# A change to a kernel

A Trainium2 kernel in raw Bass. Each change is traced through the code before it is run; then its result is given, and at the end why.

## The inputs

From the reference program:

~~~python
D_MODEL = 1024
BATCH = 1
SEQ = 128
DEPTH = 2
DEC_BATCH = 1
DEC_SEQ = 256
PAST_LEN = 128
GRID_W = 64
N_EVEN = (DEPTH + 1) // 2
N_ODD = DEPTH // 2
EPS = 1e-6
GN_EPS = 64e-5
ROPE_BASE = 10000.0
Q_BLOCK = 128
H_A = 4
DK_A = 64
DV_A = 128
ALPHA_RANK = 16
GATE_NORM = 16.0
CHUNK = 64
H_B = 8
N_B = 64
W_LORA = 64
A_LORA = 64
G_LORA = 128
H_C = 8
Q_RANK = 256
KV_RANK = 128
NOPE_C = 64
ROPE_C = 32
DV_C = 64
H_D = 4
DH_D = 64
DV_D = 128
N_EXPERTS = 16
N_GROUPS = 4
EXPERTS_PER_GROUP = N_EXPERTS // N_GROUPS
TOP_K = 2
D_FF_EXPERT = 512
MIX_WIDTH = H_A * DV_A + H_B * N_B
EVEN_SPLITS = (H_A * DK_A, H_A * DK_A, H_A * DV_A, H_A * DV_A, 2 * ALPHA_RANK,
               H_B * N_B, H_B * N_B, H_B * N_B, 2 * W_LORA, 2 * A_LORA, G_LORA)
ODD_SPLITS = (Q_RANK, KV_RANK, ROPE_C, H_D * 2 * DH_D, H_D * 2 * DH_D, H_D * DV_D)
EVEN_COLS = sum(EVEN_SPLITS)
ODD_COLS = sum(ODD_SPLITS)
kernel_name = 'hybrid_diffusion_prefix_trunk_step'
~~~

The reference program's inputs, by name, type and shape:

~~~text
x_prompt: float32 [1, 128, 1024]
x_sample: float32 [1, 256, 1024]
state_gla: float32 [1, 1, 2, 4, 64, 128]
state_rwkv: float32 [1, 1, 2, 8, 64, 64]
cache_mla_ckv: float32 [1, 1, 128, 128]
cache_mla_krope: float32 [1, 1, 128, 32]
cache_diff_k: float32 [1, 1, 4, 2, 128, 64]
cache_diff_v: float32 [1, 1, 4, 128, 128]
c: float32 [1, 1024]
c_ctx: float32 [1024]
norm_g: float32 [2, 2, 1024]
w_mod: float32 [2, 1024, 6144]
b_mod: float32 [2, 6144]
ev_w_in: float32 [1, 1024, 3488]
gla_a_up: float32 [1, 2, 16, 256]
gla_a_b: float32 [1, 2, 256]
gla_o_g: float32 [1, 128]
rw_w0: float32 [1, 2, 512]
rw_w2: float32 [1, 2, 64, 512]
rw_a0: float32 [1, 2, 512]
rw_a2: float32 [1, 2, 64, 512]
rw_g2: float32 [1, 128, 512]
rw_kk: float32 [1, 512]
rw_ka: float32 [1, 512]
rw_rk: float32 [1, 8, 64]
rw_gn_g: float32 [1, 512]
rw_gn_b: float32 [1, 512]
ev_w_out: float32 [1, 1024, 1024]
od_w_in: float32 [1, 1024, 1952]
mla_qa_g: float32 [1, 256]
mla_q_up: float32 [1, 256, 768]
mla_kva_g: float32 [1, 128]
mla_kv_up: float32 [1, 128, 1024]
mla_qn_g: float32 [1, 96]
mla_kn_g: float32 [1, 96]
diff_qn_g: float32 [1, 64]
diff_kn_g: float32 [1, 64]
diff_lam: float32 [1, 4, 64]
diff_subln_g: float32 [1, 128]
od_w_out: float32 [1, 1024, 1024]
moe_w_router: float32 [1024, 16]
moe_b_router: float32 [16]
moe_w_gate: float32 [2, 16, 1024, 512]
moe_w_up: float32 [2, 16, 1024, 512]
moe_w_down: float32 [2, 16, 512, 1024]
~~~

## The kernel

This version passes the check below. Parts that the changes do not touch are left out, as marked.

~~~python
import math
from contextlib import ExitStack
import concourse.bass as bass
from concourse import mybir
F32 = mybir.dt.float32
I32 = mybir.dt.int32
ALU = mybir.AluOpType
ACT = mybir.ActivationFunctionType
AX = mybir.AxisListType
P = 128
D = 1024
KD = D // P
# ... lines 13 to 21 left out
CHUNK = KD * 512
EWL, EAA, EGL, EAL, EKB, ER, EQ, EK_, EVB, EV, EG, EVEN = 0, 128, 256, 384, 416, 928, 1440, 1696, 1952, 2464, 2976, 3488
# ... lines 24 to 69 left out
def bc(ap, axis, n):
    a = ap.unsqueeze(axis)
    shape = list(a.shape)
    shape[axis] = n
    return a.broadcast_to(shape)
def build(nc, io, known):
    seen = {}
    count = {"pe": 0, "act": 0, "dve": 0, "pool": 0}
    with ExitStack() as ctx:
# ... lines 79 to 81 left out
        def sem(name):
            if name not in sems:
                sems[name] = ctx.enter_context(nc.semaphore(name))
            return sems[name]
        for e in count:
            sem(e)
        def tick(engine, *name):
            count[engine] += 1
            if name:
                seen[name] = (engine, count[engine])
            return sem(engine), 1
        def when(*name):
            engine, value = known.get(name, ("pe", 1)) if known is not None else ("pe", 1)
            if known and name not in known:
                raise KeyError(name)
            return sem(engine), value
        def end(engine, stage):
            seen[("end", engine, stage)] = (engine, count[engine])
# ... lines 100 to 105 left out
        PB = ctx.enter_context(nc.psum_tensor("PB", [P, 8, 512], F32))
# ... lines 107 to 125 left out
        def C(name, lo=0, n=None):
            s, w = _C[name]
            return cst[:, s + lo:s + (w if n is None else lo + n)]
# ... lines 129 to 138 left out
        ident = C("ident")
        def carve(at):
            pos = [at]
# ... lines 142 to 148 left out
        E = take(2 * EVEN).rearrange("p (t n) -> p t n", t=2)
# ... lines 150 to 159 left out
        G4 = take(4 * 512).rearrange("p (h n) -> p h n", h=4)
        TQ = take(4 * 512)
        TT = TQ.rearrange("p (j a n) -> p j a n", j=4, a=4)
        RH, UU, WW = [TQ[:, 512 * n:512 * n + 512].rearrange("p (h n) -> p h n", h=8) for n in range(3)]
        X8 = take(512).rearrange("p (h n) -> p h n", h=8)
        XT8 = take(512).rearrange("p (h n) -> p h n", h=8)
        T18 = take(512).rearrange("p (h n) -> p h n", h=8)
        LJ8 = take(512).rearrange("p (h n) -> p h n", h=8)
        QT, MT, SM = X8, LJ8, T18
# ... lines 169 to 176 left out
        stg = G4[:, 0, :].rearrange("p (h n) -> p h n", h=8)
        def place(h):
            return 4 * (h // 4) + 2 * (h % 2) + h // 2 % 2
        TURN = (0, 1, 4, 5)
        BIAS = [(33, 65), (64, 34)]
        spare = ring[:, 2 * CHUNK:3 * CHUNK]
        LA = spare[:, 0:1024].rearrange("p (t n) -> p t n", t=2)
        tg = spare[:, 1024:1792].rearrange("p (a n) -> p a n", a=3)
        GT = spare[:, 1792:2304].rearrange("p (a h n) -> p a h n", a=2, h=4)
# ... lines 186 to 191 stand in the diff
        order = [(0, 2, 1), (0, 1, 2)]
        take = carve(0)
        O = take(3 * ODD).rearrange("p (t n) -> p t n", t=3)
        rowsO = take(NROW_O)
        cdk = take(512).rearrange("p (m n) -> p m n", m=8)
        cdv = take(512).rearrange("p (h n) -> p h n", h=4)
# ... lines 198 to 255 left out
        for g in range(2):
            for n in range(7):
                stream += [("mix", MIX_EIN + n, ("ein", g, n))]
                if g:
                    stream += [("mod", ln, ("modr", *ln)) for ln in mods_chunk.get(n - 1, ())]
            stream += [("mod", ln, ("modr", *ln)) for at, ln in mods_unit.items() if at[0] == g]
# ... lines 262 to 265 left out
        stream += [("mod", ln, ("modr", *ln)) for ln in mods_units.values()]
# ... lines 267 to 297 left out
        for l in range(2):
            lead = {(0, 0): -16, (1, 2): 16}
            bases = [[16 * LOADS[PLACE[b][m]] * l + lead.get((b, m), 0) for m in range(3)] for b in range(2)]
# ... lines 301 to 308 left out
        def _(sp):
# ... lines 310 to 319 left out
            def weights(l, m, e, place, landed):
                sp.dma_start(wplace[place], io["w_moe"][l][m][bass.ds(e, 1)].rearrange("e p n -> (e p) n")).then_inc(landed, 16)
# ... lines 322 to 332 left out
            def expert(at):
                return nc.sync.value_load(xtab[0:1, at], min_val=0, max_val=NE - 1)
            def experts(l):
# ... lines 336 to 358 left out
                e3, e4 = expert(slice(3, 4)), expert(slice(4, 5))
# ... lines 360 to 373 left out
                e13, e14, e15 = [expert(slice(n, n + 1)) for n in range(NE - 3, NE)]
# ... lines 375 to 381 left out
                with sp.If(n_extra > 0):
                    X = extra_loop[l]
                    sp.wait_ge(*steps_of(L, "gu", None, NE - 1))
                    sp.wait_ge(*steps_of(L, "dn", None, NE - 1))
                    with sp.Fori(0, NX) as i:
                        e = nc.sync.value_load(xtab[0:1, bass.ds(i + NE, 1)], min_val=0, max_val=NE - 1)
                        for m in range(3):
                            sp.wait_ge(*steps_of(X, ("ga", "gu", "dn")[m], i, -1))
                            weights(l, m, e, PLACE[0][m], X["land"][0][m])
                        sp.wait_ge(*steps_of(X, "xT_p", i, -1))
                        sp.dma_start(xb[0:CAP, 0, :], Xd[bass.ds(i * CAP + XROW, CAP), :]).then_inc(X["rows"][0][0], 16)
                    sp.wait_ge(*steps_of(X, "gu", None, NX - 1))
                    sp.wait_ge(*steps_of(X, "dn", None, NX - 1))
# ... lines 395 to 417 left out
        def _(pool):
# ... lines 419 to 433 left out
            dma(g2w, io["rw_g2"], "ld_gain")
            dma(rw_gains, io["rows_gain"][0:1024].partition_broadcast(P), "ld_gain")
            dma(gla_gain, io["rows_gain"][1024:1152].partition_broadcast(P), "ld_gain")
            dma(brout[:, :], io["b_router"].partition_broadcast(P), "ld_router")
            dma(wrout[:, :], io["w_router"], "ld_router")
            def mul(out, a, b, *name):
# ... lines 440 to 459 stand in the diff
                mul(tg[:, 1, :], tg[:, 1, :], E[:, i, EK_:EK_ + 256], "gqk", g, n)
                mul(tg[:, 2, :], tg[:, 2, :], E[:, i, EK_:EK_ + 256], "gend", g, n)
            def gla_kept(g, n, d, step):
                c = (step, 1 - step)[d]
                if step:
# ... lines 465 to 470 left out
                mul(kept, SG[:, d, :, :], bc(dec, 2, 128), "kept", g, n, step)
            def prep(g, n, a, name, i):
                pool.wait_ge(*when(name, g, n))
                k = tok[n % 2]
                rows = kkn[:, i, :] if a == 0 else E[:, i, ER:ER + 512]
                mul(k[:, a, :], k[:, a, :], rows, "tok" + name, g, n)
            def all_units(g):
                for n, (i, d) in enumerate(units[g]):
                    lvl = C("lvl0") if d == 0 else C("lvl1")
                    more = n + 1 < len(units[g])
# ... lines 481 to 486 stand in the diff
                            gla_kept(g, n, d, 0)
                        if v == 4 and more:
                            prep(g, n + 1, 0, "e_exc", units[g][n + 1][0])
                        if v == 5 and more:
                            prep(g, n + 1, 1, "e_inc", units[g][n + 1][0])
# ... lines 492 to 558 left out
        def _(pe):
            reader = [None] * 8
            def claim(b, *name):
                if reader[b] is not None:
                    pe.wait_ge(*when(*reader[b]))
                reader[b] = name
            def mm(out, lhsT, rhs, start=True, stop=True, **k):
                return nc.tensor.matmul(out, lhsT, rhs, start=start, stop=stop, **k)
            def tp(out, in_, n=P):
                return nc.tensor.transpose(out, in_, ident[0:n, 0:n])
# ... lines 569 to 580 left out
            def mod_columns(l, n, bank, b, at=0):
                pe.wait_ge(*when("mrow", l, n))
                if at == 0:
                    claim(bank, "modT", l, n)
                reader[bank] = ("modT", l, n)
                for j in range(4):
                    ins = mm(PB[:, bank, at + 2 * j:at + 2 * j + 2], mrow[:, b, 128 * j:128 * j + 128], C("fold"))
                ins.then_inc(*tick("pe", "modp", l, n))
            def spread_gates(l, s, ns=range(4)):
                for n in ns:
# ... lines 591 to 593 left out
                    mm(PB[:, bank, :], C("ones"), diag[s][:, n, :]).then_inc(*tick("pe", "spread", l, s, n))
# ... lines 595 to 601 left out
            def in_projection():
                norm(1, 0, (0,))
                for n in range(4):
# ... lines 605 to 624 left out
                    seen[("oin", n)] = ("pe", count["pe"])
# ... lines 626 to 631 left out
            def out_projection(l):
                pe.wait_ge(sem("ld_router"), 32)
                w = [chunk_landed("outp", l, n) for n in range(2)]
                for j, t in enumerate(order[l]):
                    for b in range(2):
                        pe.wait_ge(*when("mT", l, t, b))
                    for n in range(2):
# ... lines 639 to 643 left out
                        seen[("outp", l, n)] = ("pe", count["pe"])
# ... lines 645 to 673 left out
            def project(name, tiles, chunks, width, after=None):
                bank = 0
                for n in range(chunks):
# ... lines 677 to 685 left out
                    seen[(*name, n)] = ("pe", count["pe"])
                    if after:
                        after(n)
            def lora_T(g, i):
                pe.wait_ge(*when("lora", g, i))
                claim(6 + i, "loT", g, i)
                for j, (c0, n) in enumerate([(EWL, 128), (EAA, 128), (EGL, 128), (EAL, 32)]):
                    ins = tp(PB[0:n, 6 + i, 128 * j:128 * j + 128], E[:, i, c0:c0 + n])
# ... lines 694 to 700 left out
            def gla_sums(g, n):
                i, d = units[g][n]
                inc, rest = (C("le"), C("gt")) if d == 0 else (C("ge"), C("lt"))
# ... lines 704 to 708 left out
            def totals(g, n):
                i, d = units[g][n]
                la, lw = LA[:, i, 256 * d:256 * d + 256], tmpE[0]
                pe.wait_ge(*when("la", g, i))
                claim(1, "e_wc", g, n)
                for h in range(8):
                    both(lambda c, r: mm(PB[64 - 64 * c:128 - 64 * c, 1, 16 + h:17 + h], lw[r, 64 * h:64 * h + 64], C("ones")[r, 0:1]))
                for h in range(4):
# ... lines 717 to 736 stand in the diff
                if step == 0:
                    pe.wait_ge(*when("gend", g, n))
                claim(7, "gS", g, n, step)
                for h in range(4):
                    for e in range(2):
                        ins = mm(PB[64 * e:64 * e + 64, 7, 128 * h:128 * h + 128], tg[r, 2, 64 * h:64 * h + 64],
                                 E[r, i, EV + 128 * h:EV + 128 * h + 128])
                ins.then_inc(*tick("pe", "gu", g, n, step))
# ... lines 745 to 757 stand in the diff
                ins.then_inc(*tick("pe", "gr", g, n, step))
            def both(op):
                for c in range(2):
                    ins = op(c, slice(64 * c, 64 * c + 64))
                return ins
            def prep(g, n, part, banks):
                i, d = units[g][n]
                u = (g, n)
                inc, exc = (C("le"), C("lt")) if d == 0 else (C("ge"), C("gt"))
                if part == 0:
# ... lines 768 to 770 left out
                    rows = [slice(64 * d, 64 * d + 64), slice(64 - 64 * d, 128 - 64 * d)]
                    for m, bank in enumerate(banks):
                        row = BIAS[d][m]
                        mm(PB[:, bank, :], ident[rows[m], row:row + 1].broadcast_to([64, P]), aup[rows[m], :], True, False)
# ... lines 775 to 784 left out
            def turns(g, n):
                k = tok[n % 2]
                pe.wait_ge(*when("tokm", g, n))
                pe.wait_ge(*when("toke_exc", g, n))
                pe.wait_ge(*when("toke_inc", g, n))
                for j in range(4):
                    claim(TURN[j], "TT", g, n, j)
                    for a in range(4):
# ... lines 793 to 803 stand in the diff
                    for jj in range(2):
                        T = TT[:, 2 * q + jj, :, :]
                        for a in range(2):
                            for b in range(2):
                                k = slice(64 * b, 64 * b + 64)
                                ins = both(lambda c, r: mm(PB[r, first + b, 256 * jj + 128 * a:256 * jj + 128 * a + 128],
                                                           T[k, 2 + a, r], T[k, 0:2, r]))
                    ins.then_inc(*tick("pe", "gram", g, n, q))
# ... lines 812 to 828 stand in the diff
                at = 256 * (h // 2 % 2) + 128 * a + 64 * ar
# ... lines 830 to 865 stand in the diff
                    between(2 * v - 2)
                    for q in range(2):
                        pe.wait_ge(*when("T1", g, n, q, v))
# ... lines 869 to 877 stand in the diff
                k = tok[n % 2]
                for q in range(2):
                    pe.wait_ge(*when("XT", g, n, q, 5))
                    claim(q, "W", g, n, q)
                    for m in range(4):
                        h = 4 * q + 2 * (m % 2) + m // 2
                        ins = both(lambda c, r: mm(PB[r, q, 64 * m:64 * m + 64], XT8[r, 4 * q + m, :],
# ... lines 885 to 888 left out
                    product(4 + q, 0, q, XT8, RH).then_inc(*tick("pe", "uu", g, n, q))
                claim(2, "S", g, n, 1)
                claim(3, "Y", g, n)
                for h in range(8):
                    both(lambda c, r: mm(PB[64 - 64 * c:128 - 64 * c, 2, 64 * h:64 * h + 64], k[r, 3, 64 * h:64 * h + 64],
                                         values(i, h)[r, :], h == 0, False, skip_group_check=True))
                    both(lambda c, r: mm(PB[r, 3, 64 * h:64 * h + 64], masked(h, 1, 1)[r, :], values(i, h)[r, :], h == 0, False,
                                         skip_group_check=True))
                gla_add(g, n, 1)
                claim(0, "QT", g, n)
                for h in range(8):
                    both(lambda c, r: mm(PB[r, 0, 64 * h:64 * h + 64], k[r, 1, 64 * h:64 * h + 64], ident[r, r], h == 0, False,
                                         skip_group_check=True))
                gla_read(g, n, 1)
                claim(1, "MT", g, n)
                for q in range(2):
                    pe.wait_ge(*when("W", g, n, q))
                    for h in range(4 * q, 4 * q + 4):
                        both(lambda c, r: mm(PB[r, 1, 64 * h:64 * h + 64], WW[r, place(h), :], k[r, 2, 64 * h:64 * h + 64]))
                        ins = both(lambda c, r: mm(PB[r, 0, 64 * h:64 * h + 64], WW[r, place(h), :], masked(h, 0, 1)[r, :], False,
                                                   h == 7, skip_group_check=True))
                ins.then_inc(*tick("pe", "maps", g, n))
                for q in range(2):
                    pe.wait_ge(*when("U", g, n, q))
                    for h in range(4 * q, 4 * q + 4):
                        both(lambda c, r: mm(PB[64 - 64 * c:128 - 64 * c, 2, 64 * h:64 * h + 64], k[r, 2, 64 * h:64 * h + 64],
                                             UU[r, place(h), :], False, False, skip_group_check=True))
                        both(lambda c, r: mm(PB[r, 3, 64 * h:64 * h + 64], masked(h, 0, 1)[r, :], UU[r, place(h), :], False, False,
                                             skip_group_check=True))
            def chain(g, n, step):
                i, d = units[g][n]
                c = (step, 1 - step)[d]
                r = slice(64 * c, 64 * c + 64)
# ... lines 922 to 927 left out
                for h in range(8):
                    new = mm(PB[64 - 64 * c:128 - 64 * c, 2, 64 * h:64 * h + 64], MT[r, h, :], state[r, h, :], False, h == 7,
                             skip_group_check=True)
                    out = mm(PB[r, 3, 64 * h:64 * h + 64], QT[r, h, :], state[r, h, :], False, h == 7, skip_group_check=True)
                new.then_inc(*tick("pe", "ms", g, n, step))
                out.then_inc(*tick("pe", "yy", g, n, step))
            def states_T(name, src):
                claim(0, name)
                for h in range(8):
                    ins = both(lambda d, r: mm(PB[r, 0, 64 * h:64 * h + 64], src[r, h, :], ident[r, r]))
# ... lines 938 to 951 left out
            def router(l):
# ... lines 953 to 960 left out
                claim(3, "place", l)
# ... lines 962 to 1029 left out
            def down(L, i, c, b, cap):
# ... lines 1031 to 1035 left out
                for h in range(2):
                    lo, hi = (slice(FS * h, FS * h + FS), slice(YS + 128 * h, YS + 128 * h + 128)) if cap == CAP else \
                        (slice(256 * h, 256 * h + 256), slice(512 + 256 * h, 768 + 256 * h))
                    for k in range(KF):
                        at = cap * k if cap == CAP else 128 * (k % 2) + 64 * (k // 2)
                        ins = strips(6 + h, hidT[:, b, at:at + cap], cap, w[:, k, :], lo, hi, k == 0, k == KF - 1)
                ins.then_inc(L["S"]["dn"], 1)
            def experts(l):
# ... lines 1044 to 1073 left out
                with pe.If(n_extra > 0):
                    X = extra_loop[l]
# ... lines 1076 to 1101 left out
            def heads_up(n):
# ... lines 1103 to 1112 left out
                ins.then_inc(*tick("pe", "up", n))
# ... lines 1114 to 1128 left out
            def attend():
# ... lines 1130 to 1154 left out
                def values(u):
                    vs = operands(u)[2]
                    pe.wait_ge(*when("probT", u))
                    claim(4 + u % 2, "ov", u)
                    w = 64 if units[u][1] < 8 else 128
                    for k, v in enumerate(vs):
                        ins = mm(PB[:, 4 + u % 2, 0:w], probT[:, u % 2, k, :], v, k == 0, k == len(vs) - 1)
                    ins.then_inc(*tick("pe", "pv", u))
# ... lines 1163 to 1303 left out
        def _(act):
            def step(ins, *name):
                ins.then_inc(*tick("act", *name))
                act.wait_ge(sem("act"), count["act"])
            def fn(out, in_, f, *name, **k):
                step(nc.scalar.activation(out, in_, f, **k), *name)
# ... lines 1310 to 1324 left out
            def square(l, s, t, *ready):
                act.wait_ge(*when(*ready))
# ... lines 1327 to 1362 left out
            def heads_raw(n):
                kind, j = head_items[n]
                act.wait_ge(*when("up", n))
# ... lines 1366 to 1380 left out
            def oin_copy(p):
# ... lines 1382 to 1384 left out
                fn(O[:, t, 512 * n:512 * n + ncol], PB[:, p % 4, 0:ncol], ACT.Copy, "oin", "evac", n, t)
# ... lines 1386 to 1389 left out
            def heads_out(n):
                kind, j = head_items[n]
                dst = hTv if kind == "q" else kT
                for b in range(2):
                    act.wait_ge(*when("heads_p", n, b))
                    fn(dst[0:96, 4 * b:4 * b + 4, 128 * j:128 * j + 128],
                       PB[0:96, 4 + b, :].rearrange("p (k n) -> p k n", k=4), ACT.Copy, "headsT", n, b)
            def pair_out(out, t, b):
                act.wait_ge(*when(out + "_p", t))
                dst = dqT if out == "dqT" else dkT
                fn(dst[:, :, 128 * t:128 * t + 128], PB[:, b, :].rearrange("p (k n) -> p k n", k=4), ACT.Copy, out, t)
# ... lines 1401 to 1432 left out
            def mod_row(l, n, bank, b):
                act.wait_ge(*when("modr", l, n))
                fn(mrow[:, b, :], PB[:, bank, :], ACT.Copy, "mrow", l, n)
# ... lines 1436 to 1442 left out
            def gla_sums(g, n):
# ... lines 1444 to 1447 left out
                fn(tg[:, 0, :], PB[:, 7, 0:256], ACT.Exp, scale=s, bias=C("bias", 7, 1))
                fn(tg[:, 1, :], PB[:, 7, 0:256], ACT.Exp, scale=-s)
                fn(tg[:, 2, :], PB[:, 7, 256:512], ACT.Exp, "g_exp", g, n, scale=s)
            def totals(g, n):
# ... lines 1452 to 1457 left out
                fn(small[:, 32:40], PB[:, 1, 16:24], ACT.Exp, "e_wc", g, n, scale=-RW / 2, bias=C("bias", 6, 1))
            def gla_turn(g, n):
                act.wait_ge(*when("gT", g, n))
                if n:
                    act.wait_ge(*when("gr", g, n - 1, 1))
                fn(GT.rearrange("p a h n -> p (a h n)"), PB[:, 7, :], ACT.Copy, "GT", g, n)
            def prep(g, n, part, banks):
# ... lines 1465 to 1474 left out
                elif part == 1:
# ... lines 1476 to 1478 left out
                    fn(k[:, 0, :], PB[:, banks[0], :], ACT.Exp, "e_exc", *u, scale=-RW / 2, bias=C("bias", 3 * d, 1))
                    act.wait_ge(*when("sum_inc", *u))
                    fn(k[:, 1, :], PB[:, banks[1], :], ACT.Exp, "e_inc", *u, scale=-RW / 2, bias=C("bias", 3 * d + 2, 1))
                else:
                    act.wait_ge(*when("rates", *u))
                    fn(tmpE[1], PB[:, banks[1], :], ACT.Exp, "e_dec", *u, scale=RW / 2, bias=C("bias", 3 * d + 1, 1))
            def turns(g, n):
                for j in (0, 2):
                    act.wait_ge(*when("tT", g, n, j))
                    fn(TT[:, j, :, :].rearrange("p a n -> p (a n)"), PB[:, TURN[j], :], ACT.Copy, "TT", g, n, j)
# ... lines 1489 to 1494 stand in the diff
                        act.wait_ge(*when("t1", g, n, q, v))
                        fn(set_of(T18, q), PB[:, q, 0:256], ACT.Copy, "T1", g, n, q, v)
                    if v == 1:
                        act.wait_ge(*when("rh", g, n))
                        fn(RH.rearrange("p h n -> p (h n)"), PB[:, 2, :], ACT.Copy, "RH", g, n, scale=-1.0)
# ... lines 1500 to 1503 left out
                    if v == 3:
                        gla_turn(g, n)
# ... lines 1506 to 1514 left out
            def chain_out(g, n):
                act.wait_ge(*when("yy", g, n, 1))
                fn(yR[:, units[g][n][0], :], PB[:, 3, :], ACT.Copy, "Y", g, n)
            def solve(g, n, first):
                for q in range(2):
                    act.wait_ge(*when("ww", g, n, q))
                    fn(set_of(WW, q), PB[:, q, 0:256], ACT.Copy, "W", g, n, q, scale=-1.0)
                if first[n]:
                    act.wait_ge(*when("gr", g, n, 1))
                    fn(oG[:, units[g][n][0], :], PB[:, 6, :], ACT.Copy, "gout", g, n)
                act.wait_ge(*when("maps", g, n))
                fn(QT.rearrange("p h n -> p (h n)"), PB[:, 0, :], ACT.Copy, "QT", g, n)
# ... lines 1527 to 1530 left out
            def silu_gate(g, i):
                fn(E[:, i, EG:EG + 512], E[:, i, EG:EG + 512], ACT.Silu, "siluG", g, i)
            def rows_copy(L, i, c, b):
                act.wait_ge(*steps_of(L, "xT_p", i, c))
                act.wait_ge(*steps_of(L, "gu", i, c - L["k"]))
                nc.scalar.activation(xT[:, b, 0:4 * CAP], PB[:, 0, 0:4 * CAP], ACT.Copy).then_inc(L["S"]["xT_a"], 1)
# ... lines 1537 to 1541 left out
            def store(L, i, c, b, row, cap):
# ... lines 1543 to 1545 left out
                nc.scalar.activation(yb[:, b, 0:n], PB[:, 6, 0:n], ACT.Copy).then_inc(L["S"]["y_a"], 1)
# ... lines 1547 to 1557 left out
            def experts(l):
                L = base_loop[l]
                rows_copy(L, None, 0, 0)
                nc.scalar.activation(xT[:, 0, 4 * CAP:8 * CAP], PB[:, 1, 0:4 * CAP], ACT.Copy).then_inc(L["S"]["xT_v"], 1)
# ... lines 1562 to 1569 left out
                for c in (FULL - 1, FULL):
                    rows_copy(L, None, c + 1, (c + 1) % 2)
                    store(L, None, c - 1, (c - 1) % 2, slice((c - 1) * CAP, c * CAP), CAP)
# ... lines 1573 to 1578 left out
                for n in (NE - 2, NE - 1):
                    store(L, None, n, n % 2, slice(n * SMALL + FULL * GRP, (n + 1) * SMALL + FULL * GRP), SMALL)
                n_extra = nc.scalar.value_load(xtab[0:1, 31:32], min_val=0, max_val=NX)
                with act.If(n_extra > 0):
                    X = extra_loop[l]
                    for b in range(2):
                        act.wait_ge(*stores_of(L, y_st[b], L["stores"][1], None, NE - 2 + b))
                    with act.Fori(0, NX) as i:
                        rows_copy(X, i, 0, 0)
                        silu(X, i, 0, 0, CAP)
                        store(X, i, 0, 0, bass.ds(i * CAP + XROW, CAP), CAP)
                    act.wait_ge(*stores_of(X, X["stores"][0][0], X["stores"][1], None, NX - 1))
                for b in range(2):
                    act.wait_ge(*stores_of(L, y_st[b], L["stores"][1], None, NE - 2 + b))
                fn(small[:, 254:255], small[:, 75:76], ACT.Copy, "y_all", l)
# ... lines 1594 to 1596 left out
            def chosen(l, t):
                act.wait_ge(sem(f"combined{t}"), 32 * (l + 1))
                fn(yg[:, t, :], yg[:, t, :], ACT.Copy, "chosen0", l, t, scale=gatek[:, t:t + 1])
# ... lines 1600 to 1724 left out
        def _(dve):
            V = nc.vector
            def step(ins, *name):
                ins.then_inc(*tick("dve", *name))
                dve.wait_ge(sem("dve"), count["dve"])
            def tt(out, a, b, op, *name):
                step(V.tensor_tensor(out, a, b, op), *name)
# ... lines 1732 to 1754 left out
            def diagonals(l, s):
                for n in range(4):
                    col = modTv[:, l, 24 * s + 16 + 4 * (n % 2):24 * s + 20 + 4 * (n % 2), n // 2]
                    tt(diag[s][:, n, :].rearrange("p (j n) -> p j n", j=4), bc(ident, 1, 4), bc(col, 2, P), ALU.mult,
# ... lines 1759 to 1806 left out
            def keys(g, i):
                kk, tmp = kkn[:, i, :], T18.rearrange("p h n -> p (h n)")
                tt(kk, E[:, i, EKB:EKB + 512], R(rowsE, "rw_kk"), ALU.mult)
# ... lines 1810 to 1813 left out
            def bonus(g, i):
                tmp = T18.rearrange("p h n -> p (h n)")
                tt(tmp, E[:, i, ER:ER + 512], E[:, i, EKB:EKB + 512], ALU.mult)
                tt(tmp, tmp, R(rowsE, "rw_rk"), ALU.mult)
                red(bon[:, i, :], h8(tmp))
            def gla_rates(g, i):
                dve.wait_ge(*when("ln", g, i))
                stt(LA[:, i, :], PB[:, 6 + i, :], 0.0, zab[:, i, :], ALU.min, ALU.subtract, "la", g, i)
            def gla_att(g, n):
                tri = C("tri0" if units[g][n][1] == 0 else "tri1", 64, 64)
                dve.wait_ge(*when("gA", g, n))
                tt(att, PB[:, 6, 0:256].rearrange("p (h n) -> p h n", h=4), bc(tri, 1, 4), ALU.mult, "gatt", g, n)
# ... lines 1826 to 1834 left out
            def gla_out(g, n):
                i = units[g][n][0]
                dve.wait_ge(*when("gr", g, n, 1))
                tt(oG[:, i, :], oG[:, i, :], PB[:, 6, :], ALU.add, "gout", g, n)
            def prep(g, n, part):
                i, d = units[g][n]
                u, k = (g, n), tok[n % 2]
                if part == 0:
                    dve.wait_ge(*when("aa", *u))
                    if n > 1:
                        dve.wait_ge(*when("ms", g, n - 2, 0))
                    stt(k[:, 2, :], tmpE[1], 1.0, kkn[:, i, :], ALU.add, ALU.mult)
                elif part == 1:
                    stt(k[:, 3, :], tmpE[1], -1.0, R(rowsE, "rw_ka"), ALU.add, ALU.mult, "rates", *u)
                elif part == 2:
                    stt(k[:, 3, :], k[:, 3, :], 2.0, E[:, i, EKB:EKB + 512], ALU.add, ALU.mult)
                elif part == 3:
# ... lines 1852 to 1854 left out
                else:
                    dve.wait_ge(*when("e_exc", *u))
                    tt(k[:, 0, :], k[:, 0, :], kkn[:, i, :], ALU.mult, "toke_exc", *u)
                    dve.wait_ge(*when("e_inc", *u))
                    tt(k[:, 1, :], k[:, 1, :], E[:, i, ER:ER + 512], ALU.mult, "toke_inc", *u)
            def turns(g, n):
                for j in (1, 3):
                    dve.wait_ge(*when("tT", g, n, j))
                    cp(TT[:, j, :, :].rearrange("p a n -> p (a n)"), PB[:, TURN[j], :], "TT", g, n, j)
# ... lines 1864 to 1869 stand in the diff
                    for b in range(2):
# ... lines 1871 to 1892 stand in the diff
                    if v == 1:
                        mod_chunk(*mods_unit[g, n], 6)
                    if v > 2 and not last:
                        prep(g, n + 1, v - 3)
                    if g and last:
# ... lines 1898 to 1908 left out
            def solve(g, n, first):
# ... lines 1910 to 1916 left out
                tt(MT, bc(C("eye"), 1, 8), PB[:, 1, :].rearrange("p (h n) -> p h n", h=8), ALU.add, "MT", g, n)
            def chain(g, n, step, first):
                i, d = units[g][n]
                c = (step, 1 - step)[d]
                r = slice(64 - 64 * c, 128 - 64 * c)
                new = SM if step == 0 else SR
                wc = small[:, 32:40]
                dve.wait_ge(*when("ms", g, n, step))
# ... lines 1925 to 1933 left out
            def gla_gated(g, i):
# ... lines 1935 to 1941 left out
                tt(o, o, E[:, i, EG:EG + 512], ALU.mult)
            def rwkv_centered(g, i, tmp):
# ... lines 1944 to 1946 left out
                tt(h8(y), h8(y), bc(small[:, 8:16], 2, 64), ALU.subtract)
# ... lines 1948 to 1950 left out
            def rwkv_scaled(g, i, tmp):
                y = yR[:, i, :]
                tt(h8(tmp), h8(E[:, i, EVB:EVB + 512]), bc(bon[:, i, :], 2, 64), ALU.mult)
# ... lines 1954 to 1999 left out
            def route(l):
                at = [0]
# ... lines 2002 to 2038 left out
                place = v16(PB[:, 3, 0:48])
# ... lines 2040 to 2092 left out
                V.tensor_copy(xT[:, b, 4 * CAP:8 * CAP], PB[:, 1, 0:4 * CAP]).then_inc(L["S"]["xT_v"], 1)
# ... lines 2094 to 2098 left out
                V.tensor_tensor(hid[:, b, 0:n], sil[:, b, 0:n], PB[:, 4 + b, 0:n], ALU.mult).then_inc(L["S"]["hid"], 1)
# ... lines 2100 to 2102 left out
                V.tensor_copy(hidT[:, b, 0:KF * cap], PB[:, 0, 0:KF * cap]).then_inc(L["S"]["hT_v"], 1)
# ... lines 2104 to 2107 left out
                V.tensor_copy(yb[:, b, n:2 * n], PB[:, 7, 0:n]).then_inc(L["S"]["y_v"], 1)
            def experts(l):
# ... lines 2110 to 2135 left out
                with dve.If(n_extra > 0):
                    X = extra_loop[l]
# ... lines 2138 to 2560 left out
~~~

## The check

Each version is built for the chip and then run in the instruction-level simulator with its race detector on. The run must end, and the outputs must be finite and agree with the reference within bounds. A version can fail by a data race, a semaphore race, a deadlock, NaN or inf, wrong values, a read of memory that it has not written, or a refusal by the build. The simulator fills memory that was never written with NaN and refuses most reads of bytes that still belong to an earlier tile.

## Change 1, to the kernel above

~~~diff
--- before.py
+++ after.py
@@ -186,6 +186,9 @@
         att = spare[:, 2304:2560].rearrange("p (h n) -> p h n", h=4)
         kept = spare[:, 2560:3072].rearrange("p (h n) -> p h n", h=4)
         zab = spare[:, 3072:4096].rearrange("p (t n) -> p t n", t=2)
+        GF = spare[:, 3072:3584].rearrange("p (b q j n) -> p b q j n", b=2, q=2, j=2)
+        def far(c):
+            return slice(64 - 64 * c, 128 - 64 * c)
         xn = tokm.rearrange("p (b c) n -> p b (c n)", b=2)
         gated = G4[:, 0, :]
         sqb = arena[:, 22352:22352 + D]
@@ -440,20 +443,22 @@
                 nc.gpsimd.tensor_tensor(out, a, b, ALU.mult).then_inc(*tick("pool", *name))
             def level_blocks(g, n, q, v, lvl):
                 w = (g, n, q)
-                bab = G4[:, 2 * q:2 * q + 2, :].rearrange("p b (j n) -> p b j n", j=2)[:, :, :, 0:64]
                 m4 = slice(4 * q, 4 * q + 4)
-                pool.wait_ge(*when("G", *w))
                 if v > 1:
                     pool.wait_ge(*when("t1", *w, v - 1))
-                elif n:
-                    pool.wait_ge(*when("ms", g, n - 1, 1))
-                mul(LJ8[:, m4, :].rearrange("p (b j) n -> p b j n", b=2), bab,
+                else:
+                    pool.wait_ge(*when("GF", g, n))
+                    if n:
+                        pool.wait_ge(*when("ms", g, n - 1, 1))
+                mul(LJ8[:, m4, :].rearrange("p (b j) n -> p b j n", b=2), GF[:, :, q, :, :],
                     bc(bc(lvl[:, 64 * v:64 * v + 64], 1, 2), 1, 2), "LJ", *w, v)
-                if v == 1:
-                    XT = XT8[:, m4, :]
-                    mul(XT.rearrange("p (b j) n -> p b j n", b=2), bab, bc(bc(lvl[:, 0:64], 1, 2), 1, 2))
-                    pool.wait_ge(sem("pool"), count["pool"])
-                    nc.gpsimd.tensor_tensor(XT, bc(C("eye"), 1, 4), XT, ALU.subtract).then_inc(*tick("pool", "XT", *w, 0))
+            def first_blocks(g, n, q, lvl):
+                w, XT = (g, n, q), XT8[:, 4 * q:4 * q + 4, :]
+                bab = G4[:, 2 * q:2 * q + 2, :].rearrange("p b (j n) -> p b j n", j=2)[:, :, :, 0:64]
+                pool.wait_ge(*when("G", *w))
+                mul(XT.rearrange("p (b j) n -> p b j n", b=2), bab, bc(bc(lvl[:, 0:64], 1, 2), 1, 2))
+                pool.wait_ge(sem("pool"), count["pool"])
+                nc.gpsimd.tensor_tensor(XT, bc(C("eye"), 1, 4), XT, ALU.subtract).then_inc(*tick("pool", "XT", *w, 0))
             def gla_rows(g, n, i):
                 pool.wait_ge(*when("g_exp", g, n))
                 mul(tg[:, 0, :], tg[:, 0, :], E[:, i, EQ:EQ + 256])
@@ -481,6 +486,9 @@
                     for v in range(1, 6):
                         for q in range(2):
                             level_blocks(g, n, q, v, lvl)
+                        if v == 1:
+                            for q in range(2):
+                                first_blocks(g, n, q, lvl)
                         if v == 2:
                             gla_rows(g, n, i)
                         if v == 3:
@@ -717,20 +725,14 @@
                     for e in range(2):
                         ins = mm(PB[64 * e:64 * e + 64, 1, 2 * h:2 * h + 2], la[:, 64 * h:64 * h + 64], C("half"))
                 ins.then_inc(*tick("pe", "totals", g, n))
-            def gla_turn(g, n):
-                pe.wait_ge(*when("gqk", g, n))
-                claim(7, "GT", g, n)
-                for a in range(2):
-                    for h in range(4):
-                        ins = both(lambda c, r: mm(PB[r, 7, 256 * a + 64 * h:256 * a + 64 * h + 64], tg[r, a, 64 * h:64 * h + 64],
-                                                   ident[r, r]))
-                ins.then_inc(*tick("pe", "gT", g, n))
-            def gla_att(g, n):
-                pe.wait_ge(*when("GT", g, n))
-                claim(6, "gatt", g, n)
-                for h in range(4):
-                    ins = both(lambda c, r: mm(PB[r, 6, 64 * h:64 * h + 64], GT[r, 1, h, :], GT[r, 0, h, :]))
-                ins.then_inc(*tick("pe", "gA", g, n))
+            def gla_turn(a, h):
+                return both(lambda c, r: mm(PB[r, 7, 256 * a + 64 * h:256 * a + 64 * h + 64], tg[r, a, 64 * h:64 * h + 64],
+                                            ident[r, r]))
+            def gla_att(h):
+                return both(lambda c, r: mm(PB[r, 6, 64 * h:64 * h + 64], GT[r, 1, h, :], GT[r, 0, h, :]))
+            def gla_values(i, h):
+                both(lambda c, r: mm(PB[r, 6, 128 * h:128 * h + 128], att[r, h, :], E[r, i, EV + 128 * h:EV + 128 * h + 128],
+                                     h == 0, False, skip_group_check=True))
             def gla_add(g, n, step):
                 i, d = units[g][n]
                 r = slice(64, 128) if (step, 1 - step)[d] else slice(0, 64)
@@ -745,13 +747,7 @@
             def gla_read(g, n, step):
                 i, d = units[g][n]
                 r = slice(64, 128) if (step, 1 - step)[d] else slice(0, 64)
-                if step == 0:
-                    pe.wait_ge(*when("gatt", g, n))
-                    claim(6, "gout", g, n)
-                    for h in range(4):
-                        both(lambda c, r: mm(PB[r, 6, 128 * h:128 * h + 128], att[r, h, :], E[r, i, EV + 128 * h:EV + 128 * h + 128],
-                                             h == 0, False, skip_group_check=True))
-                else:
+                if step:
                     pe.wait_ge(*when("gS", g, n, 0))
                 for h in range(4):
                     ins = mm(PB[r, 6, 128 * h:128 * h + 128], GT[r, 0, h, :], SG[r, d, h, :], False, h == 3, skip_group_check=True)
@@ -793,11 +789,10 @@
                         ins = tp(PB[:, TURN[j], 128 * a:128 * a + 128], k[:, a, 128 * j:128 * j + 128])
                     ins.then_inc(*tick("pe", "tT", g, n, j))
             def gram(g, n):
+                for j in range(4):
+                    pe.wait_ge(*when("TT", g, n, j))
+                gram_low(g, n)
                 for q in range(2):
-                    for j in (2 * q, 2 * q + 1):
-                        pe.wait_ge(*when("TT", g, n, j))
-                    if q:
-                        gram_low(g, n)
                     first = (6, 4)[q]
                     for b in range(2):
                         claim(first + b, "G", g, n, q)
@@ -812,17 +807,39 @@
             def gram_low(g, n):
                 for b in range(2):
                     claim(2 + b, "L0", g, n, 1)
+                    claim(b, "GF", g, n)
                 for j in range(4):
                     T = TT[:, j, :, :]
                     for b in range(2):
                         k = slice(64 * b, 64 * b + 64)
-                        ins = both(lambda c, r: mm(PB[r, 2 + b, 64 * j:64 * j + 64], T[k, 0, r], T[k, 2, r]))
+                        ins = both(lambda c, r: mm(PB[far(c), 2 + b, 64 * j:64 * j + 64], T[k, 0, r], T[k, 2, r]))
                 ins.then_inc(*tick("pe", "gramL", g, n))
+                for j in range(4):
+                    T = TT[:, j, :, :]
+                    for b in range(2):
+                        k = slice(64 * b, 64 * b + 64)
+                        ins = both(lambda c, r: mm(PB[far(c), b, 64 * j:64 * j + 64], T[k, 2, r], T[k, 0, r]))
+                ins.then_inc(*tick("pe", "gramF", g, n))
             def product(bank, at, q, left, right):
                 for m in range(4):
                     ins = both(lambda c, r: mm(PB[r, bank, at + 64 * m:at + 64 * m + 64], left[r, 4 * q + m, :],
                                                right[r, 4 * q + m, :]))
                 return ins
+            def level_first(q, beside):
+                for m in range(4):
+                    if beside:
+                        beside(q, m)
+                    ins = both(lambda c, r: mm(PB[r, q, 64 * m:64 * m + 64], LJ8[far(c), 4 * q + m, :], X8[far(c), 4 * q + m, :]))
+                return ins
+            def level_second(q, v, *w):
+                for m in range(4):
+                    at = 4 * q + m
+                    if v < 5:
+                        low = both(lambda c, r: mm(PB[far(c), q, 256 + 64 * m:320 + 64 * m], XT8[r, at, :], T18[r, at, :]))
+                    up = both(lambda c, r: mm(PB[r, 4 + q, 64 * m:64 * m + 64], T18[r, at, :], XT8[r, at, :]))
+                if v < 5:
+                    low.then_inc(*tick("pe", "dx", *w, q, v))
+                up.then_inc(*tick("pe", "dxt", *w, q, v))
             def values(i, h):
                 return E[:, i, EVB + 64 * h:EVB + 64 * h + 64]
             def masked(h, a, ar):
@@ -830,36 +847,58 @@
                 return G4[:, 2 * (h // 4) + h % 2, at:at + 64]
             def levels(g, n, last):
                 i, d = units[g][n]
-                def between(q):
+                def rh_beside(q, m):
+                    h = 4 * q + 2 * (m % 2) + m // 2
+                    ins = both(lambda c, r: mm(PB[r, 2, 64 * (4 * q + m):64 * (4 * q + m) + 64], masked(h, 1, 0)[r, :], values(i, h)[r, :]))
+                    if (q, m) == (1, 3):
+                        ins.then_inc(*tick("pe", "rh", g, n))
+                def turn_beside(q, m):
+                    ins = gla_turn(q, m)
+                    if (q, m) == (1, 3):
+                        ins.then_inc(*tick("pe", "gT", g, n))
+                def att_beside(q, m):
                     if q == 0:
+                        ins = gla_att(m)
+                        if m == 3:
+                            ins.then_inc(*tick("pe", "gA", g, n))
+                def values_beside(q, m):
+                    if m % 2 == 0:
+                        gla_values(i, 2 * q + m // 2)
+                def ready(v):
+                    if v == 1:
                         for p in range(2):
                             pe.wait_ge(*when("G", g, n, p))
                         claim(2, "RH", g, n)
-                        for h in range(8):
-                            ins = both(lambda c, r: mm(PB[r, 2, 64 * place(h):64 * place(h) + 64], masked(h, 1, 0)[r, :],
-                                                       values(i, h)[r, :]))
-                        ins.then_inc(*tick("pe", "rh", g, n))
+                    if v == 3:
+                        pe.wait_ge(*when("gqk", g, n))
+                        claim(7, "GT", g, n)
+                    if v == 4:
+                        pe.wait_ge(*when("GT", g, n))
+                        claim(6, "gatt", g, n)
+                    if v == 5:
+                        pe.wait_ge(*when("gatt", g, n))
+                        claim(6, "gout", g, n)
+                beside = {1: rh_beside, 3: turn_beside, 4: att_beside, 5: values_beside}
+                def between(q):
                     if q == 1 and not last:
                         prep(g, n + 1, 0, (2, 3))
                     if q == 2:
                         mod_columns(*mods_unit[g, n], 6, 0)
-                    if q == 3:
-                        gla_turn(g, n)
                     if q == 5:
-                        gla_att(g, n)
                         gla_add(g, n, 0)
                         if not last:
                             prep(g, n + 1, 1, (2, 3))
-                    if q == 7:
+                    if q == 8:
                         gla_read(g, n, 0)
                 totals(g, n)
                 mod_rows(*mods_unit[g, n], 0, 6)
                 for v in range(1, 6):
+                    ready(v)
                     for q in range(2):
                         pe.wait_ge(*when("X", g, n, q, v - 1))
                         pe.wait_ge(*when("LJ", g, n, q, v))
                         claim(q, "T1", g, n, q, v)
-                        product(q, 0, q, LJ8, X8).then_inc(*tick("pe", "t1", g, n, q, v))
+                        level_first(q, beside.get(v)).then_inc(*tick("pe", "t1", g, n, q, v))
                         if (v, q) == (1, 0):
                             mod_rows(*mods_unit[g, n], 1, 6)
                             gla_sums(g, n)
@@ -869,9 +908,8 @@
                         pe.wait_ge(*when("XT", g, n, q, v - 1))
                         if v < 5:
                             claim(q, "X", g, n, q, v)
-                            product(q, 256, q, XT8, T18).then_inc(*tick("pe", "dx", g, n, q, v))
                         claim(4 + q, "XT", g, n, q, v)
-                        product(4 + q, 0, q, T18, XT8).then_inc(*tick("pe", "dxt", g, n, q, v))
+                        level_second(q, v, g, n)
                     between(2 * v - 1)
             def solve(g, n):
                 i, d = units[g][n]
@@ -1489,6 +1527,8 @@
             def set_of(ap, q):
                 return ap[:, 4 * q:4 * q + 4, :].rearrange("p h n -> p (h n)")
             def levels(g, n, last):
+                act.wait_ge(*when("gramF", g, n))
+                fn(GF.rearrange("p b q j n -> p b (q j n)"), PB[:, 0:2, 0:256], ACT.Copy, "GF", g, n)
                 totals(g, n)
                 for v in range(1, 6):
                     for q in range(2):
@@ -1864,6 +1904,13 @@
             def gram(g, n):
                 d = units[g][n][1]
                 tri, lvl_t = (C("tri0"), C("lvl1")) if d == 0 else (C("tri1"), C("lvl0"))
+                dve.wait_ge(*when("gramL", g, n))
+                for q in range(2):
+                    X = X8[:, 4 * q:4 * q + 4, :]
+                    tt(X.rearrange("p (b j) n -> p b j n", b=2),
+                       PB[:, 2:4, 128 * q:128 * q + 128].rearrange("p b (j n) -> p b j n", j=2),
+                       bc(bc(lvl_t[:, 0:64], 1, 2), 1, 2), ALU.mult, "L0", g, n, q)
+                    tt(X, bc(C("eye"), 1, 4), X, ALU.subtract, "X", g, n, q, 0)
                 for q in range(2):
                     first = (6, 4)[q]
                     dve.wait_ge(*when("gram", g, n, q))
@@ -1871,22 +1918,18 @@
                         tt(G4[:, 2 * q + b, :].rearrange("p (x n) -> p x n", x=4),
                            PB[:, first + b, :].rearrange("p (x n) -> p x n", x=4), bc(tri, 1, 4), ALU.mult,
                            *(("G", g, n, q) if b else ()))
-                    dve.wait_ge(*when("gramL", g, n))
-                    X = X8[:, 4 * q:4 * q + 4, :]
-                    tt(X.rearrange("p (b j) n -> p b j n", b=2),
-                       PB[:, 2:4, 128 * q:128 * q + 128].rearrange("p b (j n) -> p b j n", j=2),
-                       bc(bc(lvl_t[:, 0:64], 1, 2), 1, 2), ALU.mult, "L0", g, n, q)
-                    tt(X, bc(C("eye"), 1, 4), X, ALU.subtract, "X", g, n, q, 0)
             def levels(g, n, last):
                 for v in range(1, 6):
                     if v == 4:
                         gla_att(g, n)
-                    for q in range(2):
-                        m4 = slice(4 * q, 4 * q + 4)
-                        if v < 5:
+                    if v < 5:
+                        for q in range(2):
+                            m4 = slice(4 * q, 4 * q + 4)
                             dve.wait_ge(*when("dx", g, n, q, v))
                             tt(X8[:, m4, :], X8[:, m4, :], PB[:, q, 256:512].rearrange("p (h n) -> p h n", h=4),
                                ALU.subtract, "X", g, n, q, v)
+                    for q in range(2):
+                        m4 = slice(4 * q, 4 * q + 4)
                         dve.wait_ge(*when("dxt", g, n, q, v))
                         tt(XT8[:, m4, :], XT8[:, m4, :], PB[:, 4 + q, 0:256].rearrange("p (h n) -> p h n", h=4),
                            ALU.subtract, "XT", g, n, q, v)
~~~

### Trace

**1. Hunks in order.**
- Names: `GF` is `spare[:, 3072:3584]`, over the first half of `zab`. `far(c)` is the other 64 partitions.
- Pool: `LJ8` comes from `GF`. `XT8` is built in `first_blocks`, after both v=1 LJ blocks.
- Pool loop: a `first_blocks` call at v=1.
- PE gla: helpers per head replace whole-bank loops (banks 6, 7). `gla_read` loses its values part.
- PE `gram`: `gram_low` comes first and adds banks 0, 1, tick `gramF`. L0 goes to `far(c)`.
- PE `level_first`, `level_second`: operands in crossed halves.
- PE `levels`: `ready(v)`, `beside`; `gla_read` step 0 moves from `between(7)` to `between(8)`.
- ACT: one copy of banks 0 and 1 into `GF`.
- DVE: X is built before G. Each level does both X updates, then both XT updates.

**2. Shape and mapping of GF.** `gramF` writes `PB[far(c), b, 64*j...]` for j=0..3, and the copy takes `PB[:, 0:2, 0:256]`, shape [128,2,256]. `GF` as b, (q j n) is 2 by 256, so j = 2q+jj. `GF[:, :, q, :, :]` is [128,2,2,64], equal to `LJ8[:, m4]` as (b j), with m = 2b+jj. `rh_beside` uses h = 4q+2(m%2)+m//2; q=1, m=3 gives h=7, and `place(7)` = 4+2+1 = 7 = 4q+m. The indices agree for m=0 too (h=4q, place 4q).

**3. Do the halves meet?** `X8` for chunk c lies on `far(c)`, since L0 is written there; `LJ8` is there too. `level_first` uses both at `far(c)` and writes r, so T18 is on r. `XT8` comes from `G4`, on r. Low: `XT8[r]`, `T18[r]` into `far(c)`, subtracted from X8 there. Up: both on r, into r, subtracted from XT8. Every matmul has equal start partitions for lhsT and rhs. `solve` reads only `XT8[r]`, and `X8` becomes `QT` afterwards. The algebra is preserved.

**4. Is the missing `tri` mask on GF a wrong value?** Old `bab` was `T[k,2,r]` by `T[k,0,r]` times `tri`; GF holds the same product unmasked. LJ multiplies by `lvl[:, 64v...]`. The constants are not printed, but L0 was already built from unmasked PSUM with `lvl_t` alone and had to match the transposed `XT8` block, which does have `tri`. For v=0 the level mask is therefore sufficient; v=1..5 belong to the same family, though that is an inference. The masks must also be alike in both halves, which a 64-token local pattern implies.

**5. PSUM row tiles.** The Trainium skill on PSUM warns that different row tiles writing one bank and quadrant together collide. GF bank b takes only rows `64*b`, as does bank 2+b for L0. In `level_first`, bank q's partitions r come from rows `far(c)`; in low, partitions `far(c)` come from rows r. Both give each half one row tile, the opposite one. RH, turn, att and values go to banks 2, 7, 6, 6, each r to r. Later W (r to r, bank q) sits behind `claim(q, "W")`, whose reader T1 has waited for the PE. No overlap is found.

**6. Bank claims, unit n.** After turns, readers of 0, 1, 4, 5 are TT. `gram_low` claims 2, 3 (L0) and 0, 1 (GF). G claims 6, 7, then 4, 5. `totals` claims bank 1 and so waits for GF; `claim(0, "T1")` also waits GF. DVE reads banks 2, 3 after `gramL`; RH's `claim(2)` waits L0 of q=1. At v=3 `claim(7)` waits the earlier reader; at v=4 and v=5 bank 6 passes to gatt, then gout, each waited for.

**7. Does ACT's new wait close a cycle?** `gramF` needs the TT copies, which stand in `turns`, and readers of banks 2, 3. Where bank 3's earlier reader is `Y` from ACT's `chain_out`, old `gram_low` claimed it too, before PE totals, which ACT's levels needed, so it already precedes ACT levels. PE then waits for GF, ACT's first act there. No cycle.

**8. Levels, first trip.** Pool: LJ(1,q=0), LJ(1,q=1) after GF, then G, then XT 0. PE first half needs X 0 and LJ 1; the second half needs T1 and XT 0. DVE makes X first, then G, and RH waits for both G in `ready(1)`, so all come. The rh tick is on q=1, m=3, before the t1 matmul of that m; program counts and issue order agree, and matmuls complete in program order.

**9. Middle and last trips.** v=3: `gqk` is made by Pool after LJ(2), with nothing from v=3. `gT` fires before t1(q=1), and ACT waits for it after its T1 copies. v=4: DVE starts with `gla_att`, waiting `gA`, issued within q=0's first half, which needs X(3) and LJ(4), both earlier. v=5: `gatt` is ready; heads are (0,1) at q=0 and (2,3) at q=1. h=0 has start true on both halves, the rest false on other columns, then `gla_read` adds. In the second half DVE waits dx(0), dx(1), dxt(0), dxt(1); PE needs none of that level's results between them. For v=5 `low` is neither made nor used.

**10. Tick order of dx and dxt.** In `level_second` the final low is issued before the final up, and dx takes the lower count. DVE writes X8 after dx, while only up matmuls remain, reading T18 and XT8. XT8 is written after dxt. This is ordered.

**11. Reuse across units.** LJ8 was MT: Pool waits `ms` of n-1, step 1. For n=0 GF puts it behind earlier PE work. X8 was QT: DVE now waits `gramL` only, still later on the PE than the chain's reads. GF(n+1) is written after gramF(n+1); Pool's last GF reads gave LJ(5,q), which PE awaited earlier.

**12. GF over zab.** `gla_rates` on DVE reads `zab[:, i, :]`, and GF covers all of i=0. PE's `totals` still waits "la", but comes after `gramF`. GF's write follows TT from DVE, whose steps each wait for their own completion, so a rate traced before DVE `turns` is ordered. The calls' placement is left out. Bank 6 also holds the rates' input; G claims it for this unit, suggesting setup precedes units. For g=1 the zab write comes after group 0's PE work on the natural ordering. This stays unproved, not faulty.

**13. Later `gr` of step 0.** `gla_read` moves behind v=5's first half. The DVE write of SG for step 0 is in left-out lines. If it waits on `gr`, no cycle appears, since v=5's first half needs level-4 results, LJ(5) and gatt, not `gr`. If it leaned on placement, dxt(5) still follows gr.

**14. Weighing.** No printed line gives a fault. The riskiest new access is ACT's GF write over zab, ordered through `pe.wait_ge(*when("TT", g, n, j))` if the rates precede the turns. The SG update and level masks carry smaller doubt. The forecast is a pass.

Verdict before the run: it passes the check (chance of passing: 80 in 100).

### Result

The version passed the check. It also gave the right result on a Trainium2 chip.

## Why change 1 passed

A near version failed with a data race:

~~~text
PsumBankConflict: PSUM bank conflict (core 0): DVE READ(PB) and the earlier PE WRITE(PB) both use PSUM bank 6, partitions 0-31, and nothing orders them: the earlier instruction is PE instruction #463 and engine DVE is only synchronized with PE instructions through #462.
Prior Instruction I-1827 :  PE Matmult out=[dt.float32@PB_set+3264:[[4096, 64], [1, 64]]] in=[dt.float32@ring_set+10176:[[12288, 64], [1, 64]], dt.float32@ring_set+10432:[[12288, 64], [1, 64]]] start_tensor_calc=True stop_tensor_calc=True tile_size=(64, 64) tile_position=(0, 0) 
[cut]
~~~

From that version to this one:

~~~diff
--- before.py
+++ after.py
@@ -828,7 +828,7 @@
             def level_first(q, beside):
                 for m in range(4):
-                    ins = both(lambda c, r: mm(PB[r, q, 64 * m:64 * m + 64], LJ8[far(c), 4 * q + m, :], X8[far(c), 4 * q + m, :]))
                     if beside:
                         beside(q, m)
+                    ins = both(lambda c, r: mm(PB[r, q, 64 * m:64 * m + 64], LJ8[far(c), 4 * q + m, :], X8[far(c), 4 * q + m, :]))
                 return ins
             def level_second(q, v, *w):
~~~

`level_first` interleaves two counted streams on the one `pe` semaphore. `tick` numbers an increment when it is called: `att_beside` takes `gA` inside `beside(q, m)`, and `t1` is taken after `level_first` returns. The counts hold only if the last beside matmul is issued before the last level matmul. This version calls `beside(q, m)` first and then assigns `ins`, so both orders are side, then t1. The Trainium skill's TensorE page says MATMULs start and complete in program order, so the count that `gA` names is reached by the `gA` matmul.

The near version issues the level matmul first. At m=3 the earlier increment then sits on the t1 matmul, while `gA` still holds the lower number. DVE's `gla_att` wait passes one matmul pair too early. The message fits: offset 3264 = 6*512 + 192 is head 3 in bank 6, and its operands, at ring 10176 and 10432, are `GT` heads 3 of a=0 and a=1. PE #463 is the unfinished attention matmul; DVE is synchronized through #462, likely the last t1 matmul. The DVE read is likely the `att` multiply, since the message does not name it. `rh` and `gT` use the same pattern. The ordering rule comes from the code's `tick` and the skill page; the conflict comes from the message.

The trace in hindsight. The forecast was right. Step 8 decided it: it placed the `rh` tick before the t1 matmul of the same m and said "program counts and issue order agree". Step 9 repeated this for `gT`, and step 10 for `dx` and `dxt`. For `gA`, step 9 checked what the wait needs but did not state the count order; the same `level_first` line settles it. Steps 4, 12 and 13 rested on constants, call placement or the SG update, which are left out: the pass settles the values of the masks, the `zab` overlap and the moved `gr` for the checked run. The trace named no second fault.

To carry over. When matmuls of two purposes are interleaved and both increment one counting semaphore, compare the order of the `tick` calls with the issue order of the instructions that carry them, at the last trip of the loop.
